# A change to a kernel

A Trainium2 kernel in raw Bass. Each change is traced through the code before it is run; then its result is given, and at the end why.

## The inputs

From the reference program:

~~~python
D_MODEL = 1024
BATCH = 1
SEQ = 1024
DEPTH = 1
SB_HEADS = 8
SB_HEAD_DIM = D_MODEL // SB_HEADS
SB_WIDTH = SB_HEADS * SB_HEAD_DIM
SB_BLOCK = 128
HG_HEADS = 8
HG_KEY_DIM = 128
HG_VAL_DIM = D_MODEL // HG_HEADS
HG_KEY_WIDTH = HG_HEADS * HG_KEY_DIM
HG_VAL_WIDTH = HG_HEADS * HG_VAL_DIM
HG_CHUNK = 64
N_BRANCHES = 2
RMS_EPS = 1e-6
IN_WIDTHS = (SB_WIDTH, SB_WIDTH, SB_WIDTH, SB_WIDTH,
             HG_KEY_WIDTH, HG_KEY_WIDTH, HG_VAL_WIDTH, HG_VAL_WIDTH,
             N_BRANCHES * D_MODEL)
IN_WIDTH = sum(IN_WIDTHS)
kernel_name = "hybrid_stickbreak_hgrn2_gated"
_drawn_inputs = setup_inputs
def setup_inputs(seed: int = 0) -> dict:
    key = jax.random.key(seed)
    ks = jax.random.split(key, 11)
    f32 = jnp.float32
    x = jax.random.normal(ks[0], (BATCH, SEQ, D_MODEL), f32)
    norm_g = 1.0 + 0.02 * jax.random.normal(ks[1], (DEPTH, D_MODEL), f32)
    w_in = jax.random.normal(ks[2], (DEPTH, D_MODEL, IN_WIDTH), f32) * D_MODEL ** -0.5
    b_gate = 0.1 * jax.random.normal(ks[3], (DEPTH, N_BRANCHES * D_MODEL), f32)
    lb_logits = 0.5 * jax.random.normal(ks[4], (DEPTH + 1, HG_HEADS, HG_KEY_DIM), f32)
    hg_norm_g = 1.0 + 0.02 * jax.random.normal(ks[5], (DEPTH, HG_HEADS, HG_VAL_DIM), f32)
    w_sb_proj = jax.random.normal(ks[6], (DEPTH, SB_WIDTH, D_MODEL), f32) * SB_WIDTH ** -0.5
    w_hg_proj = jax.random.normal(ks[7], (DEPTH, HG_VAL_WIDTH, D_MODEL), f32) * HG_VAL_WIDTH ** -0.5
    w_out = jax.random.normal(ks[8], (DEPTH, D_MODEL, D_MODEL), f32) * D_MODEL ** -0.5
    final_norm_g = 1.0 + 0.02 * jax.random.normal(ks[9], (D_MODEL,), f32)
    return {"x": x, "norm_g": norm_g, "w_in": w_in, "b_gate": b_gate, "lb_logits": lb_logits,
            "hg_norm_g": hg_norm_g, "w_sb_proj": w_sb_proj, "w_hg_proj": w_hg_proj,
            "w_out": w_out, "final_norm_g": final_norm_g}
def setup_inputs(seed=0):
    import zlib
    import numpy as np
    out = dict(_drawn_inputs(seed))
    spreads = {}
    factors = {'norm_g': 4.786,
     'b_gate': 4.224,
     'lb_logits': 3.246,
     'hg_norm_g': 8.0,
     'final_norm_g': 2.849}
    for name, (base, spread) in spreads.items():
        noise = np.random.default_rng([zlib.crc32(name.encode()), seed]).standard_normal(out[name].shape)
        drawn = base * np.exp(spread * noise) if base else spread * noise
        out[name] = __import__('jax').numpy.asarray(drawn.astype(out[name].dtype))
    for name, factor in factors.items():
        out[name] = (out[name] * factor).astype(out[name].dtype)
    return out
~~~

## The kernel

This version passes the check below. Parts that the changes do not touch are left out, as marked.

~~~python
from contextlib import ExitStack
import concourse.bass as bass
from concourse import mybir
F32 = mybir.dt.float32
F32R = mybir.dt.float32r
I32 = mybir.dt.int32
ACT = mybir.ActivationFunctionType
ALU = mybir.AluOpType
P = 128
D = 1024
S = 1024
KT = D // P
NT = S // P
HEADS = 8
HALF = S // 2
QUAD = KT // 2
# ... lines 17 to 21 left out
MASKED = 5
IDENT_MADE = 2
SPARED_MADE = 6
CONSTANTS = SPARED_MADE + 2 * MASKED
SB_Q, SB_K, SB_V, SB_Z, HG_Q, HG_F, HG_I, HG_Z, GATES = range(9)
# ... lines 27 to 33 stand in the diff
FIRST_BLOCKS = ((0, 0), (1, 0), (0, 1), (1, 1))
SPLITS_BEFORE = {s: max(SPLIT_ORDER.index(t) for t in range(s + 1)) + 1 for s in range(PRODUCTS)}
RAW_T7, RAW_T5, RAW_T6, RAW_T4 = range(1, 5)
HEAD_PAIRS = ((SB_Q, SB_K), (SB_V, SB_Z), (HG_Q, HG_F), (HG_I, HG_Z))
QK_PAIR, VZ_PAIR, QF_PAIR, IZ_PAIR, GATE_PAIR = range(5)
N_HEAD_PAIRS = HEADS * len(HEAD_PAIRS)
N_GATE_PANELS = 2 * D // P
N_GATE_PAIRS = N_GATE_PANELS // 2
N_PAIRS = N_HEAD_PAIRS + N_GATE_PAIRS
POINTS = 4 * PRODUCTS
PAIR_POINTS = 2 * PRODUCTS
# ... lines 45 to 53 left out
OSB_TIMES_Z = {2: (0,), 3: (2, 3), 4: (1,), 5: (4,), 6: (5,), 7: (6, 7)}
OSB_GATED = {3: (0,), 4: (2, 3), 5: (1,), 6: (4,), 7: (5, 6, 7)}
OSB_ORDER = (0, 2, 3, 1, 4, 5, 6, 7)
HG_PANEL0 = KT
OUT_PANEL0 = 2 * KT
OUT_COLUMNS = (2, 3, 0, 1, 4, 5, 6, 7)
# ... lines 60 to 71 left out
def need(engine, semaphore, value):
    if isinstance(value, int) and value <= 0:
        return
    engine.wait_ge(semaphore, value)
def products_before(n, s):
# ... lines 77 to 83 stand in the diff
    with ctx:
        def sem(name):
            return ctx.enter_context(nc.semaphore(name))
        KB = 1024
        BLOCK = 4 * KB
# ... lines 89 to 92 left out
        a_hi = [place(f"a_hi{s}", s * OPERAND, [QUAD, HALF], F32R) for s in range(PRODUCTS)]
        a_lo = [place(f"a_lo{s}", s * OPERAND + 8 * KB, [QUAD, HALF], F32R) for s in range(PRODUCTS)]
# ... lines 95 to 98 left out
        raw_s2 = place("raw_s2", P6 * OPERAND + 8 * KB, [QUAD, HALF])
        a21_hi = place("a21_hi", P3 * OPERAND, [QUAD, HALF], F32R)
        a21_lo = place("a21_lo", P3 * OPERAND + 8 * KB, [QUAD, HALF], F32R)
        W = PRODUCTS * OPERAND
# ... lines 103 to 108 left out
        w_hi = place("w_hi", W + 8 * KB, [4, KT, P], F32R)
        w_lo = place("w_lo", W + 24 * KB, [4, KT, P], F32R)
# ... lines 111 to 153 left out
        lb = place("lb", at + 256, [HEADS])
        one_m_lb = place("one_m_lb", at + 288, [HEADS])
# ... lines 156 to 161 left out
        raw_s4 = raw_a12
# ... lines 163 to 169 left out
        osb_hi = tiles("osb_hi", lambda e: own_tile(e, 0), F32R)
        osb_lo = tiles("osb_lo", lambda e: own_tile(e, 1), F32R)
# ... lines 172 to 175 left out
        OHG = OPERAND
        ohg_hi = tiles("ohg_hi", lambda e: OHG + 2 * e * BLOCK, F32R)
        ohg_lo = tiles("ohg_lo", lambda e: OHG + (2 * e + 1) * BLOCK, F32R)
# ... lines 179 to 194 left out
        banks = ctx.enter_context(nc.psum_tensor("banks", [P, 8, HALF], F32))
        pj = [banks[:, 0, :], banks[:, 1, :]]
# ... lines 197 to 206 left out
        const_made = sem("const_made")
# ... lines 208 to 224 left out
        lb_step = sem("lb_step")
# ... lines 226 to 230 left out
        product_done = sem("product_done")
        block_taken = sem("block_taken")
        first_taken = sem("first_taken")
        p1_copied = sem("p1_copied")
# ... lines 235 to 247 left out
        v_made = sem("v_made")
# ... lines 249 to 285 left out
        osb_split = sem("osb_split")
# ... lines 287 to 289 left out
        ohg_split = sem("ohg_split")
        panel_loaded = [sem("panel_loaded0"), sem("panel_loaded1")]
        panel_hi = sem("panel_hi")
        panel_ready = sem("panel_ready")
        panel_done = sem("panel_done")
        gate_loaded = [sem("gate_loaded0"), sem("gate_loaded1")]
        gated = sem("gated")
# ... lines 297 to 311 left out
        def halfs(t, b):
            return t[:, b * HALF:(b + 1) * HALF]
# ... lines 314 to 456 left out
        def _(pool):
# ... lines 458 to 468 left out
            for level in range(MASKED):
                size = 1 << level
                pairs = P // 2 // size
# ... lines 472 to 492 left out
            def split(n, order, s, raw):
                place_in = order.index(s) + 1
                pool.wait_ge(hi_ready, PRODUCTS * n + place_in)
                tt(part_of(b_lo, s), raw, part_of(b_hi, s).bitcast(F32), ALU.subtract).then_inc(w_ready, 1)
# ... lines 497 to 504 left out
            def sum_t4(n, raw=w_raw):
                pool.wait_ge(raw_sum, 4 * n + RAW_T6)
                tt(part_of(b_sum, P4), raw_block(1, 0, raw), t2[:, :, :].rearrange("p k e -> p (k e)"), ALU.subtract).then_inc(raw_sum, 1)
            def freed(n, s):
                pool.wait_ge(product_done, products_before(n - 1, s))
            t2_flat = t2[:, :, :].rearrange("p k e -> p (k e)")
            for i, (rows, panel) in enumerate(FIRST_BLOCKS):
                pool.wait_ge(hi_ready, i + 1)
                hi, lo = first_weights(rows, panel)
                tt(lo.rearrange("p k e -> p (k e)"), raw_block(rows, panel), hi.rearrange("p k e -> p (k e)").bitcast(F32),
                   ALU.subtract).then_inc(w_ready, 1 if i < 3 else 4)
            for k in range(QUAD):
                pool.wait_ge(a_ready, k + 1)
                pool.wait_ge(xn_ready, QUAD + k + 1)
                tt(raw_a11[:, k, :], a_hi[P1][:, k, :].bitcast(F32), a_lo[P1][:, k, :].bitcast(F32), ALU.add).then_inc(a_back, 1)
            def second_low(rows, panel, made):
                pool.wait_ge(hi_ready, PRODUCTS + made)
                hi, lo = second_weights(rows, panel)
# ... lines 523 to 528 left out
            tt(flat(raw_a12), flat(a_hi[P2]).bitcast(F32), flat(a_lo[P2]).bitcast(F32), ALU.add).then_inc(a_back, 1)
            pool.wait_ge(first_rows_done, 1)
            second_low(*FIRST_BLOCKS[3], 4)
            def prepare(n, raw=w_raw, loaded=w_loaded, count=None):
                pool.wait_ge(loaded, 32 * n if count is None else count)
# ... lines 534 to 556 left out
            def split_panel(t, hi, lo):
                pool.wait_ge(panel_hi, t + 1)
                nc.gpsimd.tensor_tensor(lo, w_raw[:, t % 2, :, :], hi.bitcast(F32), ALU.subtract).then_inc(panel_ready, 1)
            for t in range(HG_PANEL0 + KT - 1):
                if t < 2:
                    pool.wait_ge(product_done, PRODUCTS * (N_PAIRS - 1) + (P7 if t == 0 else P2) + 1)
                split_panel(t, w_hi[:, t % 2, :, :], w_lo[:, t % 2, :, :])
            for e in range(KT):
                if e == 2:
                    split_panel(LAST_HG_PANEL, w_hi[:, 1, :, :], w_lo[:, 1, :, :])
                hi, lo = out_weights(OUT_COLUMNS[e])
                split_panel(out_panel(e), hi, lo)
        @block.scalar
        def _(act):
            def copy(dst, src):
                return nc.scalar.activation(dst, src, ACT.Copy)
            act.wait_ge(const_made, IDENT_MADE)
# ... lines 574 to 597 left out
            def split(n, s, raw=w_raw, loaded=w_loaded, count=None):
                if made_by(s):
                    act.wait_ge(raw_sum, 4 * n + made_by(s))
                else:
                    act.wait_ge(loaded, 32 * n if count is None else count)
                act.wait_ge(product_done, products_before(n - 1, s))
                copy(part_of(b_hi, s), raw_operand(s, raw)).then_inc(hi_ready, 1)
            def first_high(k):
                act.wait_ge(xT_done, k + 1)
                nc.scalar.activation(a_hi[P1 if k < QUAD else P2][:, k % QUAD, :], xT_bank(k), ACT.Copy,
                                     scale=ng[:, k:k + 1]).then_inc(a_hi_ready, 1)
            def second_high(k):
                act.wait_ge(xT_done, KT + k + 1)
                hi = a21_hi if k < QUAD else a_hi[P4]
                nc.scalar.activation(hi[:, k % QUAD, :], xT_bank(KT + k), ACT.Copy, scale=ng[:, k:k + 1]).then_inc(a2_hi_ready, 1)
            def take_first(i, done):
                act.wait_ge(product_done, done)
                copy(first_out[:, i, :], banks[:, i % 2 if i in (0, 3) else 1 - i % 2, :]).then_inc(first_copied, 1)
# ... lines 616 to 622 stand in the diff
            load_small(0, KT, norm_g[0].rearrange("(k p) -> k p", p=P))
            load_small(KT, KT, lb_logits[0])
            load_small(2 * KT, KT, lb_logits[1])
            load_small(3 * KT, KT, hg_norm_g[0])
# ... lines 627 to 655 left out
            sum_high(P6, raw_s2, s2_made)
            sum_high(P5, raw_s1, s1_made)
            take_first(1, 3)
            take_first(3, PRODUCTS)
# ... lines 660 to 662 left out
            copy(q_hi[:, :], first_out[:, 0:2, :].rearrange("p a n -> p (a n)")).then_inc(q_hi_ready, 1)
            for t in SPLIT_ORDER[:2]:
                split(2, t)
            def take_second(tokens, panel, done):
# ... lines 667 to 680 stand in the diff
            def take_c11(n, dst):
                copy(halfs(dst, 0), pair_bank(n, P1)).then_inc(first_taken, 1)
            def copy_p1(pair, n):
                act.wait_ge(product_done, PRODUCTS * n + 1)
                act.wait_ge(block_taken, 5 * n - 2)
                copy(u3[:, :], pair_bank(pair, P1)).then_inc(p1_copied, 1)
            def pair_point(pair, n, p, next_raw=(), last=False):
                if p == 1:
                    split(n, P4)
                    copy_p1(pair, n)
                following = {6: P1, 7: P7, 9: P6, 10: P5, 11: P2, 12: P3}
                if p in following and not last:
                    split(n + 1, following[p], *next_raw)
            def k_split(h):
                act.wait_ge(block_taken, 5 * (4 * h) + 4)
                copy(k_hi[:, :], k_raw[:, :]).then_inc(k_hi_ready, 1)
            def q_split(h):
                act.wait_ge(block_taken, 5 * (4 * h) + 5)
                act.wait_ge(first_taken, 4 * h + 1)
# ... lines 700 to 704 left out
            def take_turned(h, j, part):
                g = turn_group(j, part)
                first = 4 * part
# ... lines 708 to 720 left out
            def finish_sb(h, b):
                act.wait_ge(pv_done, 8 * h + 4 * b + 4)
                copy(halfs(o_sb, b), attended).then_inc(sb_taken, 1)
            def attend_hg(a, u):
# ... lines 725 to 738 left out
                if u == 11:
                    act.wait_ge(ho_done, a + 1)
                    for b in range(2):
                        nc.scalar.activation(halfs(scT, b), halfs(hb, b), ACT.Square).then_inc(sq_done, 1)
                        nc.scalar.activation(halfs(sq_hi, b), halfs(hb, b), ACT.Square).then_inc(sq_hi_ready, 1)
                if u == 12:
                    act.wait_ge(hn_done, a + 1)
                    for b in range(2):
                        nc.scalar.activation(halfs(scT, b), (turned, attended)[b], ACT.Sqrt, bias=EPS).then_inc(rms_done, 1)
            def high_part(h, i):
                hi, raw, made = ((qk_hi, scT, 1), (pair_hi, pair_raw, 2), (quad_hi, quad_raw, 4))[i]
                act.wait_ge(product_made, 4 * h + made)
                nc.scalar.activation(hi[:, :], raw[:, :], ACT.Copy, scale=float(P)).then_inc(part_hi, 1)
            def first_half(h, attend):
                a = h - 1
                for u in range(POINTS):
# ... lines 755 to 757 left out
                    if u == 9:
                        act.wait_ge(product_done, PRODUCTS * n + P2 + 1)
                        need(act, sb_stored, 16 * h)
                        take_c11(pair, q_raw)
                    if u == PAIR_POINTS + 9:
                        act.wait_ge(product_done, PRODUCTS * n + P2 + 1)
# ... lines 764 to 774 left out
            def second_half(h):
                for u in range(POINTS):
# ... lines 777 to 781 left out
                    if u == 9:
                        act.wait_ge(product_done, PRODUCTS * n + P2 + 1)
                        need(act, hg_stored, 16 * h)
                        take_c11(pair, hq)
                    if u == PAIR_POINTS + 9:
                        act.wait_ge(product_done, PRODUCTS * n + P2 + 1)
# ... lines 788 to 798 left out
                    if u == 13:
                        act.wait_ge(block_taken, 5 * (4 * h + 2) + 4)
                        nc.scalar.activation(forget[:, :], forget[:, :], ACT.Sigmoid).then_inc(hf_sig, 1)
                        act.wait_ge(hf_sig, h + 1)
                        nc.scalar.activation(forget[:, :], forget[:, :], ACT.Identity, scale=one_m_lb[:, bass.ds(h, 1)],
                                             bias=lb[:, bass.ds(h, 1)]).then_inc(forget_ready, 1)
                        act.wait_ge(forget_ready, h + 1)
                        nc.scalar.activation(hk[:, :], forget[:, :], ACT.Identity, scale=-1.0, bias=1.0).then_inc(hk_ready, 1)
                    if u == 15:
                        act.wait_ge(block_taken, 5 * (4 * h + 2) + 5)
                        act.wait_ge(first_taken, 4 * h + 3)
# ... lines 810 to 819 left out
            def finish_gate(g):
                act.wait_ge(block_taken, 5 * (N_HEAD_PAIRS + g) + 5)
# ... lines 822 to 825 left out
            def osb_sigmoid(e):
                act.wait_ge(osb_times_z, OSB_ORDER.index(e) + 1)
                nc.scalar.activation(osb_z[e][:, :], osb_z[e][:, :], ACT.Sigmoid).then_inc(osb_sig_done, 1)
            def osb_high(e):
                act.wait_ge(osb_gated, OSB_ORDER.index(e) + 1)
                copy(osb_hi[e][:, :], osb_raw[e][:, :]).then_inc(osb_hi_ready, 1)
            def fetch_ohg(e):
                act.dma_start(ohg_raw[e][:, :], ohg_d[e]).then_inc(ohg_loads(e)[0], 16)
                act.dma_start(z_in[e % 2][:, :], hz_d[e]).then_inc(ohg_loads(e)[0], 16)
# ... lines 835 to 837 left out
            def split_panel(t, hi):
                act.wait_ge(panel_loaded[t % 2], 16 * (t // 2) + 16)
                copy(hi, w_raw[:, t % 2, :, :]).then_inc(panel_hi, 1)
            for g in range(N_GATE_PAIRS):
# ... lines 842 to 844 left out
                for p in range(PAIR_POINTS):
# ... lines 846 to 853 left out
                    if p == 9:
                        act.wait_ge(product_done, done + P2 + 1)
# ... lines 856 to 859 left out
                        make_gate(g, 0, slice(0, HALF), pair_bank(n, P1)).then_inc(first_taken, 1)
                    if p == 12:
                        act.wait_ge(block_taken, 5 * n + 4)
                        make_gate(g, 1, slice(0, S), gate_out[1][:, :]).then_inc(gate_made[1], 1)
                    for e in OSB_FETCHED.get((g, p), ()):
# ... lines 865 to 869 left out
                        if e == 6:
                            act.wait_ge(product_done, done + P1 + 1)
                        fetch_osb(e)
                    if p == 9:
                        for e in OSB_TIMES_Z.get(g, ()):
                            osb_sigmoid(e)
                    if p == 7 and not final:
                        for e in OSB_GATED.get(g, ()):
# ... lines 878 to 880 left out
                    if final and p == 8:
                        split_panel(0, w_hi[:, 0, :, :])
            def fetch_gate(t):
                for b in range(2):
                    if t > 0:
                        act.wait_ge(gated, 2 * (t - 1) + b + 1)
# ... lines 887 to 902 stand in the diff
                if t + 2 < KT:
                    act.wait_ge(ohg_step, 2 * t + 1)
                    act.wait_ge(ohg_sig_done, t + 1)
                    fetch_ohg(t + 2)
            t = HG_PANEL0 + KT - 3
            act.wait_ge(panel_done, 2 * t)
            split_panel(t + 1, w_hi[:, (t + 1) % 2, :, :])
            split_panel(out_panel(0), out_weights(OUT_COLUMNS[0])[0])
            fetch_gate(t + 1)
            split_panel(out_panel(1), out_weights(OUT_COLUMNS[1])[0])
            act.wait_ge(panel_done, 2 * t + 2)
            split_panel(LAST_HG_PANEL, w_hi[:, 1, :, :])
            fetch_gate(t + 2)
            act.wait_ge(panel_done, 2 * t + 4)
            split_panel(out_panel(2), out_weights(OUT_COLUMNS[2])[0])
            act.wait_ge(panel_done, 4 * KT)
            for e in range(3, KT):
                split_panel(out_panel(e), out_weights(OUT_COLUMNS[e])[0])
            act.wait_ge(panel_ready, OUT_PANEL0 + KT)
# ... lines 922 to 934 left out
        def _(dve):
# ... lines 936 to 938 left out
            def scale_x(first, n):
                for i in range(first, first + n):
                    dve.wait_ge(rms_x, i + 1)
                    v.reciprocal(rstd[:, i:i + 1], rstd[:, i:i + 1]).then_inc(rstd_ready, 1)
                    dve.wait_ge(rstd_ready, i + 1)
                    v.tensor_scalar(x_tok[:, i, :], x_tok[:, i, :], rstd[:, i:i + 1], None, ALU.mult).then_inc(xn_ready, 1)
            def low_part(s, k, g, made):
                dve.wait_ge(a_hi_ready, made)
                v.scalar_tensor_tensor(out=a_lo[s][:, k % QUAD, :], in0=xT_bank(g), scalar=ng[:, k:k + 1],
                                       in1=a_hi[s][:, k % QUAD, :].bitcast(F32), op0=ALU.mult, op1=ALU.subtract).then_inc(a_ready, 1)
            def second_low(k):
                dve.wait_ge(a2_hi_ready, k + 1)
                hi, lo = (a21_hi, a21_lo) if k < QUAD else (a_hi[P4], a_lo[P4])
                v.scalar_tensor_tensor(out=lo[:, k % QUAD, :], in0=xT_bank(KT + k), scalar=ng[:, k:k + 1],
                                       in1=hi[:, k % QUAD, :].bitcast(F32), op0=ALU.mult, op1=ALU.subtract).then_inc(a2_ready, 1)
            def from_bank(dst, k, other, op):
                return v.scalar_tensor_tensor(out=dst[:, k % QUAD, :], in0=xT_bank(KT + k), scalar=ng[:, k:k + 1],
                                              in1=other[:, k % QUAD, :], op0=ALU.mult, op1=op)
            def make_s3(k):
                dve.wait_ge(a_back, k + 1)
                from_bank(raw_s3, k, raw_a11, ALU.subtract).then_inc(s3_made, 1)
# ... lines 960 to 969 stand in the diff
            dve.wait_ge(small_ready, 1)
            tt(lb_low, lb_low, lb_high, ALU.subtract).then_inc(lb_step, 1)
            second_low(0)
            make_s3(0)
# ... lines 974 to 983 left out
            for k in range(QUAD, KT):
                dve.wait_ge(s3_made, k - QUAD + 1)
                from_bank(raw_s2, k, raw_s3, ALU.add).then_inc(s2_made, 1)
            for k in range(QUAD, KT):
                dve.wait_ge(a_raw_ready, k - QUAD + 1)
                from_bank(raw_s1, k, raw_a21, ALU.add).then_inc(s1_made, 1)
            dve.wait_ge(s2_made, QUAD)
            low_sum(P7, raw_s3, 1)
            dve.wait_ge(a_back, QUAD + 1)
            tt(flat(raw_s4), flat(raw_a12), flat(raw_s2), ALU.subtract).then_inc(s4_made, 1)
            dve.wait_ge(s4_made, 1)
            low_sum(P6, raw_s2, 2)
            dve.wait_ge(k_hi_ready, 1)
            tt(k_lo[:, :], first_out[:, 2:4, :].rearrange("p a n -> p (a n)"), k_hi[:, :].bitcast(F32), ALU.subtract).then_inc(qk_split, 1)
# ... lines 998 to 1007 stand in the diff
                    dve.wait_ge(block_taken, 5 * n + taken)
                tt(dst, bank, other, ALU.add).then_inc(block_taken, 1)
            def take_u2(pair, n):
                dve.wait_ge(p1_copied, n + 1)
                take(n, 0, P6 + 1, u2[:, :], pair_bank(pair, P6), u3[:, :])
            def take_u3(pair, n):
                take(n, 1, P7 + 1, u3[:, :], pair_bank(pair, P7), u2[:, :])
            def take_c22(pair, n, h=None):
                second = {QK_PAIR: k_raw, VZ_PAIR: z_out, QF_PAIR: forget, IZ_PAIR: z_out}
                if pair < GATE_PAIR:
                    dst = second[pair]
                else:
                    dst = gate_out[1]
                if pair == VZ_PAIR:
                    need(dve, z_stored, 32 * h)
                if pair == IZ_PAIR:
                    dve.wait_ge(z_stored, 32 * h + 16)
                take(n, 2, P5 + 1, halfs(dst, 1), pair_bank(pair if pair < GATE_PAIR else n, P5), u3[:, :])
# ... lines 1026 to 1045 left out
            def weigh(h, j):
# ... lines 1047 to 1049 left out
                last = v.tensor_tensor_scan(own, own, spared[:, ::-1], 1.0, ALU.mult, ALU.max)
                if j:
                    last.then_inc(own_done, 1)
                    dve.wait_ge(own_done, 7 * h + j)
                    others = kappa[j % 2][:, S - n:S - P][:, ::-1]
# ... lines 1055 to 1061 stand in the diff
            def grow(m):
                size = 1 << (m - 1)
                pairs = S // (2 * size)
                def pairs_of(t):
                    return t[:, :].rearrange("p (c two b) -> p c two b", two=2, b=size)
                even, odd = (pairs_of(forget)[:, :, z, 0:1] for z in range(2))
                q_odd, k_even = pairs_of(hq)[:, :, 1, :], pairs_of(hk)[:, :, 0, :]
                tt(q_odd, q_odd, even.broadcast_to([P, pairs, size]), ALU.mult).then_inc(grown, 1)
                tt(k_even, k_even, odd.broadcast_to([P, pairs, size]), ALU.mult).then_inc(grown, 1)
                return even, odd
            def multiply_totals(a, m, even, odd):
                dve.wait_ge(grown, 14 * a + 2 * m)
                total = chunk_total[:, :].unsqueeze(2) if m == LEVELS else even
                tt(total, even, odd, ALU.mult).then_inc(decayed, 1)
            def product(out_, q, k):
                tt(out_, q, k, ALU.mult).then_inc(product_made, 1)
            def low_products(h, i):
                hi, lo, raw = ((qk_hi, qk_lo, scT), (pair_hi, pair_lo, pair_raw), (quad_hi, quad_lo, quad_raw))[i]
                dve.wait_ge(part_hi, 3 * h + i + 1)
                v.scalar_tensor_tensor(out=lo[:, :], in0=raw[:, :], scalar=float(P), in1=hi[:, :].bitcast(F32),
                                       op0=ALU.mult, op1=ALU.subtract).then_inc(sums_ready, 1)
            def make_hq(h):
                dve.wait_ge(hq_sig, h + 1)
                tt(hq[:, :], hq[:, :], scT[:, :], ALU.mult).then_inc(hq_ready, 1)
            def prepare_scores(h):
# ... lines 1087 to 1089 left out
                tt(hq[:, :], hq[:, :], forget[:, :], ALU.mult).then_inc(decayed, 1)
# ... lines 1091 to 1103 left out
            def take_quads(a, b, bank, taken):
                dst = halfs(scT, b).rearrange("p (n i f) -> p n i f", n=NT // 2, f=4)[:, :, :, 2:4]
                src = bank.rearrange("p (key n i query) -> p key n i query", key=2, n=NT // 2, query=2)
                for key in range(2):
                    dve.wait_ge(const_made, CONSTANTS)
# ... lines 1109 to 1112 left out
            def take_scores(a):
                for n in range(1, 5):
                    dve.wait_ge(hs_done, TAKEN * a + n)
                tt(scT[:, :].rearrange("p (n t) -> p n t", n=NT), hb.rearrange("p (n t) -> p n t", n=NT),
                   ident[:, :].unsqueeze(1).broadcast_to([P, NT, P]), ALU.mult).then_inc(hs_taken, 1)
                dve.wait_ge(const_made, CONSTANTS)
# ... lines 1119 to 1122 left out
                take_quads(a, 1, turned, 2)
            def take_rest_of_quads(a):
                for n in range(5, 7):
                    dve.wait_ge(hs_done, TAKEN * a + n)
# ... lines 1127 to 1137 stand in the diff
                    dve.wait_ge(const_made, CONSTANTS)
                    dve.wait_ge(hs_taken, TAKEN * a + TAKEN_AT.get(u - 1, 6))
                    for first in range(0, P, 32):
                        rows = slice(first, first + 32)
                        last = v.copy_predicated(chunks[rows, :, rows].rearrange("p n (i two b) -> p n i two b", two=2, b=size)[:, :, :, 1, :],
                                                 level_mask[rows, u - 1, first // 2:first // 2 + 16].bitcast(I32).rearrange("p (i b) -> p i b", b=size)
                                                 .unsqueeze(1).broadcast_to([32, NT, 16 // size, size]),
                                                 half[rows, 0:NT * 16].rearrange("p (n i b) -> p n i b", n=NT, b=size))
                    last.then_inc(hs_taken, TAKEN_AT[u] - TAKEN_AT.get(u - 1, 6))
                multiply_totals(a, u, even, odd)
            def carry_states(a):
                dve.wait_ge(kv_done, a + 1)
                dve.wait_ge(decayed, 8 * a + 8)
                for n in range(NT - 1):
# ... lines 1152 to 1154 left out
                    else:
                        dve.wait_ge(state_step, 7 * a + n)
                        v.scalar_tensor_tensor(out=new, in0=hk[:, (n - 1) * P:n * P], scalar=chunk_total[:, n:n + 1],
                                               in1=kv, op0=ALU.mult, op1=ALU.add).then_inc(state_step, 1)
            def take_output(a):
                for b in range(2):
                    dve.wait_ge(sq_hi_ready, 2 * a + b + 1)
                    tt(halfs(sq_lo, b), halfs(scT, b), halfs(sq_hi, b).bitcast(F32), ALU.subtract).then_inc(sq_split, 1)
                for b in range(2):
                    v.tensor_scalar(halfs(hq, b), halfs(hb, b), hgn[:, bass.ds(a, 1)], None, ALU.mult).then_inc(on_done, 1)
            def invert(a, i):
                dve.wait_ge(rms_done, 2 * a + i // 2 + 1)
                v.reciprocal(quarter(scT, i), quarter(scT, i)).then_inc(recip_done, 1)
            def normalize(a):
                dve.wait_ge(recip_done, 4 * a + 4)
                dve.wait_ge(on_done, 2 * a + 2)
                tt(hq[:, :], hq[:, :], scT[:, :], ALU.mult).then_inc(hg_norm, 1)
            def first_half(h, n, pairs, attend):
                a = h - 1
                qk = pairs[0] == QK_PAIR
                parts = [(pair if pair < GATE_PAIR else i) for i, pair in enumerate(pairs)]
                if attend:
                    take_scores(a)
                    take_rest_of_quads(a)
# ... lines 1179 to 1186 stand in the diff
                take_c12(pairs[0], n)
                if attend:
                    take_level(a, 6)
                take_c21(pairs[0], n, h)
                if attend:
                    take_level(a, 7)
# ... lines 1193 to 1200 left out
                take_c22(pairs[1], n + 1, h)
                if attend:
                    take_output(a)
                take_c12(pairs[1], n + 1)
                if attend:
                    invert(a, 0)
                take_c21(pairs[1], n + 1, h)
# ... lines 1208 to 1222 stand in the diff
                take_c22(QF_PAIR, n, h)
                weigh(h, 4)
                take_c12(QF_PAIR, n)
                weigh(h, 5)
# ... lines 1227 to 1235 left out
                take_c22(IZ_PAIR, n + 1, h)
                prepare_quads(h)
                low_products(h, 1)
                low_products(h, 2)
                take_c12(IZ_PAIR, n + 1)
# ... lines 1241 to 1247 stand in the diff
                second_half(i + 1, True)
            dve.wait_ge(pv_done, 8 * HEADS)
            dve.wait_ge(z_stored, 32 * HEADS)
            def osb_multiply(e):
                dve.wait_ge(*osb_loads(e))
                tt(osb_raw[e][:, :], osb_raw[e][:, :], osb_z[e][:, :], ALU.mult).then_inc(osb_times_z, 1)
            def osb_gate(e):
                dve.wait_ge(osb_sig_done, OSB_ORDER.index(e) + 1)
                tt(osb_raw[e][:, :], osb_raw[e][:, :], osb_z[e][:, :], ALU.mult).then_inc(osb_gated, 1)
            def osb_low(e):
                dve.wait_ge(osb_hi_ready, OSB_ORDER.index(e) + 1)
                tt(osb_lo[e][:, :], osb_raw[e][:, :], osb_hi[e][:, :].bitcast(F32), ALU.subtract).then_inc(osb_split, 1)
            def split_ohg(e):
                raw, z = ohg_raw[e][:, :], z_in[e % 2][:, :]
                dve.wait_ge(*ohg_loads(e))
                tt(raw, raw, z, ALU.mult).then_inc(ohg_step, 1)
                dve.wait_ge(ohg_step, 2 * e + 1)
                dve.wait_ge(ohg_sig_done, e + 1)
                tt(raw, raw, ohg_sig[e][:, :], ALU.mult).then_inc(ohg_step, 1)
                dve.wait_ge(ohg_step, 2 * e + 2)
                v.tensor_copy(ohg_hi[e][:, :], raw).then_inc(ohg_hi_ready, 1)
                dve.wait_ge(ohg_hi_ready, e + 1)
                tt(ohg_lo[e][:, :], raw, ohg_hi[e][:, :].bitcast(F32), ALU.subtract).then_inc(ohg_split, 1)
            a = HEADS - 1
            n = N_HEAD_PAIRS
            take_scores(a)
# ... lines 1274 to 1281 stand in the diff
            take_level(a, 6)
            take_c21(GATE_PAIR, n)
            take_level(a, 7)
            n += 1
# ... lines 1286 to 1289 left out
            take_c22(GATE_PAIR, n)
            take_output(a)
            take_c12(GATE_PAIR, n)
            for i in range(3):
                invert(a, i)
            dve.wait_ge(gate_stored[0], 16)
            take_c21(GATE_PAIR, n)
            invert(a, 3)
            normalize(a)
            for g in range(2, N_GATE_PAIRS):
                n += 1
                last_pair = g == N_GATE_PAIRS - 1
                take_u2(n, n)
                for e in OSB_GATED.get(g, ())[:1 if last_pair else None]:
# ... lines 1304 to 1313 stand in the diff
                    for e in OSB_TIMES_Z[g]:
                        osb_multiply(e)
                take_c12(GATE_PAIR, n)
                if last_pair:
# ... lines 1318 to 1322 left out
                take_c21(GATE_PAIR, n)
            def gate_sb(t, b):
                dve.wait_ge(panel_done, 2 * t + b + 1)
                dve.wait_ge(gate_loaded[b], 16 * t + 16)
                tt(halfs(y_sum[:, t, :], b), pj[b], gate_in[:, b, :], ALU.mult).then_inc(gated, 1)
# ... lines 1328 to 1336 stand in the diff
                    dve.wait_ge(panel_done, 2 * KT + 2 * t + b + 1)
                    dve.wait_ge(gate_loaded[b], 16 * (KT + t) + 16)
                    tt(gate_in[:, b, :], pj[b], gate_in[:, b, :], ALU.mult).then_inc(y_part, 1)
                    dve.wait_ge(y_part, 2 * t + b + 1)
                    y = halfs(y_sum[:, t, :], b)
                    tt(y, y, gate_in[:, b, :], ALU.add).then_inc(gated, 1)
                    dve.wait_ge(gated, 2 * KT + 2 * t + b + 1)
                    v.tensor_copy(halfs(y_hi[t], b), y).then_inc(y_hi_ready, 1)
                    dve.wait_ge(y_hi_ready, 2 * t + b + 1)
                    tt(halfs(y_lo[t], b), y, halfs(y_hi[t], b).bitcast(F32), ALU.subtract).then_inc(y_ready, 1)
            dve.wait_ge(x_again_in, 16 * NT)
            dve.wait_ge(y_ready, 2 * KT)
            def last_norm(i):
# ... lines 1350 to 1352 left out
                for cols in (cols for tile, cols in NORM_PIECES if tile == i):
                    v.scalar_tensor_tensor(out=res[:, i, cols], in0=res[:, i, cols], scalar=rstd[:, i:i + 1], in1=fg[:, cols],
                                           op0=ALU.mult, op1=ALU.mult).then_inc(normed, 1)
            dve.wait_ge(fg_in, 16)
            for g in range(2 * NT):
# ... lines 1358 to 1360 left out
                tt(res[:, i, cols], out_bank(g), x_again[:, i, cols], ALU.add).then_inc(res_ready, 1)
                if g == NT:
                    dve.wait_ge(left_done, NT)
                    v.tensor_scalar(left_ss[:, :], left_ss[:, :], 1.0 / D, EPS, ALU.mult, ALU.add).then_inc(left_mean, 1)
# ... lines 1365 to 1367 left out
        def _(pe):
            mm = nc.tensor.matmul
            pe.wait_ge(const_made, IDENT_MADE)
# ... lines 1371 to 1379 left out
            def product_waits(n, s):
                if s == P1:
                    pe.wait_ge(w_ready, PRODUCTS * n + 1)
                if s == P6:
                    pe.wait_ge(w_ready, PRODUCTS * n + SPLITS_BEFORE[P6])
                    need(pe, first_taken, n)
                if s == P7:
                    pe.wait_ge(w_ready, PRODUCTS * n + SPLITS_BEFORE[P7])
                    need(pe, block_taken, 5 * (n - 1) + 4)
                if s == P5:
                    pe.wait_ge(w_ready, PRODUCTS * n + SPLITS_BEFORE[P5])
                    pe.wait_ge(block_taken, 5 * n)
                if s == P2:
                    pe.wait_ge(w_ready, PRODUCTS * n + SPLITS_BEFORE[P2])
                    pe.wait_ge(block_taken, 5 * n + 1)
                if s == P3:
                    pe.wait_ge(w_ready, PRODUCTS * n + SPLITS_BEFORE[P3])
                    pe.wait_ge(block_taken, 5 * n + 3)
                if s == P4:
                    pe.wait_ge(w_ready, PRODUCTS * n + SPLITS_BEFORE[P4])
            def project(parity, n, p):
# ... lines 1401 to 1404 left out
                if p % 2 == 1:
                    last.then_inc(product_done, 1)
# ... lines 1407 to 1443 left out
            def attend_hg(a, u):
# ... lines 1445 to 1447 left out
                if u == 0:
# ... lines 1449 to 1453 left out
                    sum_up(halfs(hb, 1), halfs(qk_hi, 1), halfs(qk_lo, 1)).then_inc(hs_done, 1)
# ... lines 1455 to 1457 left out
                    sum_up(turned, halfs(quad_hi, 1), halfs(quad_lo, 1)).then_inc(hs_done, 2)
# ... lines 1459 to 1506 left out
            def turn_inputs(a):
                pe.wait_ge(block_taken, 5 * (4 * a + 3) + 5)
                pe.wait_ge(first_taken, 4 * a + 4)
# ... lines 1510 to 1551 left out
            def first_block(tokens, panel, k, weights=first_weights, bank=None):
                bank = banks[:, panel if bank is None else bank, :]
                hi, lo = weights(k // QUAD, panel)
# ... lines 1555 to 1558 left out
                for z, (w, t) in enumerate(((hi, h_hi), (hi, h_lo), (lo, h_hi))):
                    last = mm(bank, w[:, k % QUAD, :], t[:, k % QUAD, :], start=k == 0 and z == 0, stop=k == KT - 1 and z == 2,
                              skip_group_check=True)
# ... lines 1562 to 1571 left out
            last.then_inc(product_done, 1)
# ... lines 1573 to 1582 left out
            last.then_inc(product_done, 1)
            for k in range(KT):
# ... lines 1585 to 1588 left out
                if k == KT - 1:
                    last.then_inc(product_done, 1)
# ... lines 1591 to 1596 left out
                    pe.wait_ge(s3_made, k)
                    pe.wait_ge(a_raw_ready, k)
                    turn_second(5 + k)
            last.then_inc(product_done, 4)
            for i, ((tokens, panel), bank) in enumerate(SECOND_BLOCKS.items()):
# ... lines 1602 to 1615 stand in the diff
            with pe.Fori(0, HEADS - 1) as i:
                first_half(i + 1)
                second_half(i + 1)
            for g in range(N_GATE_PAIRS):
                for p in range(PAIR_POINTS):
# ... lines 1621 to 1650 stand in the diff
                c, i = g // NT, g % NT
                hi, lo = (w_hi, w_lo) if c == 0 else (wo_hi, wo_lo)
                dst = out_bank(g)[:, first * P:(first + n) * P].rearrange("p (g e) -> p g e", g=n)
                for k in range(KT):
                    for z, (y, w) in enumerate(((y_hi, hi), (y_lo, hi), (y_hi, lo))):
                        last = mm(dst, tile(y[k], i), w[:, first:first + n, k, :], start=k == 0 and z == 0, stop=k == KT - 1 and z == 2)
# ... lines 1657 to 1660 left out
            pe.wait_ge(panel_ready, OUT_PANEL0 + 4)
            for g in range(2):
                out_group(g, 0, 2).then_inc(out_done, 1)
            for g in range(2, 2 * NT):
                if g == NT // 2:
                    pe.wait_ge(y_ready, 2 * KT)
                if g == NT:
                    pe.wait_ge(panel_ready, OUT_PANEL0 + KT)
# ... lines 1669 to 1682 left out
~~~

## The check

Each version is built for the chip and then run in the instruction-level simulator with its race detector on. The run must end, and the outputs must be finite and agree with the reference within bounds. A version can fail by a data race, a semaphore race, a deadlock, NaN or inf, wrong values, a read of memory that it has not written, or a refusal by the build. The simulator fills memory that was never written with NaN and refuses most reads of bytes that still belong to an earlier tile.

## Change 1, to the kernel above

~~~diff
--- before.py
+++ after.py
@@ -27,7 +27,7 @@
 P1, P6, P7, P5, P2, P3, P4 = range(7)
 PRODUCTS = 7
 PAIR_BANKS = ((0, 1, 2, 3), (1, 0, 3, 2))
-SECOND_BLOCKS = {(1, 0): 4, (1, 1): 5, (0, 0): 6, (0, 1): 7}
+SECOND_BLOCKS = {(1, 0): 4, (0, 0): 5, (1, 1): 2, (0, 1): 3}
 SPLIT_ORDER = (P1, P7, P6, P5, P2, P3, P4)
 FIRST_SUM = 9
 SMALL_AT = 3 * P
@@ -77,7 +77,7 @@
     if isinstance(n, int) and n == 0:
         return PRODUCTS
     if isinstance(n, int) and n == 1:
-        return {P2: PRODUCTS + 3, P3: PRODUCTS + 3, P4: 2 * PRODUCTS, P6: PRODUCTS}.get(s, 1)
+        return {P2: PRODUCTS + 2, P3: PRODUCTS + 2, P4: 2 * PRODUCTS, P6: PRODUCTS}.get(s, 1)
     return PRODUCTS * n + s + 1
 def build(nc, x, norm_g, w_in, b_gate, lb_logits, hg_norm_g, w_sb, w_hg, w_out, final_g, out):
     ctx = ExitStack()
@@ -616,7 +616,7 @@
             def sum_high(s, raw, made):
                 act.wait_ge(made, QUAD if s != P3 else 1)
                 if s == P3:
-                    act.wait_ge(product_done, PRODUCTS + 2)
+                    act.wait_ge(product_done, PRODUCTS + 3)
                 copy(flat(a_hi[s]), flat(raw)).then_inc(s_hi_ready, 1)
             def load_small(row, n, src):
                 act.dma_start(small_rows[row:row + n, :], src).then_inc(small_in, 16)
@@ -667,14 +667,14 @@
                 act.wait_ge(product_done, PRODUCTS + done)
                 return copy(halfs((turn_in, z_out)[panel], tokens), banks[:, SECOND_BLOCKS[tokens, panel], :])
             take_second(1, 0, 1).then_inc(p1_copied, 2)
+            take_second(0, 0, 2).then_inc(first_taken, 2)
+            for t in SPLIT_ORDER[2:4]:
+                split(2, t)
             act.wait_ge(qk_split, 2)
-            take_second(1, 1, 2).then_inc(block_taken, 5)
+            take_second(1, 1, 3).then_inc(block_taken, 5)
             sum_high(P3, raw_s4, s4_made)
             act.wait_ge(lb_step, 1)
             nc.scalar.activation(lb[:, :], lb_low, ACT.Sigmoid).then_inc(lb_step, 1)
-            for t in SPLIT_ORDER[2:4]:
-                split(2, t)
-            take_second(0, 0, 3).then_inc(first_taken, 2)
             for t in SPLIT_ORDER[4:-1]:
                 split(2, t)
             take_second(0, 1, PRODUCTS).then_inc(block_taken, 5)
@@ -887,16 +887,18 @@
                     else:
                         act.wait_ge(raw_sum, 4 * N_PAIRS)
                     act.dma_start(gate_in[:, b, :], halfs(gate_d[t], b)).then_inc(gate_loaded[b], 16)
+            split_panel(1, w_hi[:, 1, :, :])
             fetch_gate(0)
+            fetch_ohg(0)
             finish_gate(N_GATE_PAIRS - 1)
             for i in range(2):
                 act.wait_ge(gate_stored[i], 16 * N_GATE_PAIRS)
             act.wait_ge(product_done, PRODUCTS * N_PAIRS)
-            fetch_ohg(0)
             fetch_ohg(1)
             for t in range(HG_PANEL0 + KT - 4 + 1):
                 need(act, panel_done, 2 * t)
-                split_panel(t + 1, w_hi[:, (t + 1) % 2, :, :])
+                if t > 0:
+                    split_panel(t + 1, w_hi[:, (t + 1) % 2, :, :])
                 if t < KT:
                     gate_ohg(t)
                 fetch_gate(t + 1)
@@ -960,10 +962,9 @@
             def low_sum(s, raw, made):
                 dve.wait_ge(s_hi_ready, made)
                 tt(flat(a_lo[s]), flat(raw), flat(a_hi[s]).bitcast(F32), ALU.subtract).then_inc(s_ready, 1)
-            scale_x(0, 3)
+            scale_x(0, 4)
             dve.wait_ge(small_turned, 1)
             v.tensor_copy(small[:, :], xT_bank(KT - 1)[:, SMALL_AT:SMALL_AT + 6 * KT]).then_inc(small_ready, 1)
-            scale_x(3, 1)
             for k in range(KT):
                 low_part(P1 if k < QUAD else P2, k, k, k + 1)
             scale_x(4, 4)
@@ -998,10 +999,6 @@
             dve.wait_ge(q_hi_ready, 1)
             tt(q_lo[:, :], first_out[:, 0:2, :].rearrange("p a n -> p (a n)"), q_hi[:, :].bitcast(F32), ALU.subtract).then_inc(qk_split, 1)
             low_sum(P5, raw_s1, 3)
-            low_sum(P3, raw_s4, 4)
-            dve.wait_ge(lb_step, 2)
-            v.tensor_scalar(one_m_lb[:, :], lb[:, :], -1.0, 1.0, ALU.mult, ALU.add).then_inc(lb_step, 1)
-            dve.wait_ge(lb_step, 3)
             def take(n, taken, products, dst, bank, other):
                 dve.wait_ge(product_done, PRODUCTS * n + products)
                 if taken:
@@ -1055,7 +1052,10 @@
                     last = v.tensor_tensor_scan(others, others, others, kappa[j % 2][:, S - P:S - P + 1], ALU.mult, ALU.min)
                 last.then_inc(w_done, 1)
             def differences(h):
-                dve.wait_ge(block_taken, 5 * (4 * h + 1) + 5)
+                if isinstance(h, int) and h == 0:
+                    dve.wait_ge(p1_copied, 2)
+                else:
+                    dve.wait_ge(block_taken, 5 * (4 * h + 1) + 5)
                 dve.wait_ge(first_taken, 4 * h + 2)
                 tt(v_diff[:, 1:S], turn_in[:, 1:S], turn_in[:, 0:S - 1], ALU.subtract).then_inc(v_made, 1)
                 v.tensor_copy(v_diff[:, 0:1], turn_in[:, 0:1]).then_inc(v_made, 1)
@@ -1127,11 +1127,13 @@
                 even, odd = grow(2)
                 take_quads(a, 0, halfs(hb, 0), 4)
                 multiply_totals(a, 2, even, odd)
-            def take_level(a, u):
+            def take_level(a, u, between=None):
                 size = 1 << (u - 1)
                 dve.wait_ge(hs_done, TAKEN * a + u + 4)
                 dve.wait_ge(decayed, 8 * a + u)
                 even, odd = grow(u)
+                if between is not None:
+                    between()
                 half = halfs(hb, (u + 1) % 2)
                 chunks = scT[:, :].rearrange("p (n t) -> p n t", n=NT)
                 if size < 32:
@@ -1179,8 +1181,9 @@
                 take_u2(parts[0], n)
                 take_u3(parts[0], n)
                 if attend:
-                    take_level(a, 3)
-                take_c22(pairs[0], n, h)
+                    take_level(a, 3, lambda: take_c22(pairs[0], n, h))
+                else:
+                    take_c22(pairs[0], n, h)
                 if attend:
                     take_level(a, 4)
                     take_level(a, 5)
@@ -1208,15 +1211,16 @@
                 if qk:
                     differences(h)
                 if attend:
-                    for i in range(1, 4):
-                        invert(a, i)
+                    invert(a, 1)
+                    invert(a, 2)
             def second_half(h, attended_before):
                 n = 4 * h + 2
-                if attended_before:
-                    normalize(h - 1)
                 weigh(h, 0)
                 weigh(h, 1)
                 take_u2(QF_PAIR, n)
+                if attended_before:
+                    invert(h - 1, 3)
+                    normalize(h - 1)
                 weigh(h, 2)
                 take_u3(QF_PAIR, n)
                 weigh(h, 3)
@@ -1241,7 +1245,10 @@
                 take_c21(IZ_PAIR, n + 1, h)
             dve.wait_ge(const_made, CONSTANTS)
             differences(0)
-            dve.wait_ge(const_made, SPARED_MADE)
+            low_sum(P3, raw_s4, 4)
+            dve.wait_ge(lb_step, 2)
+            v.tensor_scalar(one_m_lb[:, :], lb[:, :], -1.0, 1.0, ALU.mult, ALU.add).then_inc(lb_step, 1)
+            dve.wait_ge(lb_step, 3)
             second_half(0, False)
             with dve.Fori(0, HEADS - 1) as i:
                 first_half(i + 1, 4 * i + 4, (QK_PAIR, VZ_PAIR), True)
@@ -1274,8 +1281,7 @@
             take_rest_of_quads(a)
             take_u2(n, n)
             take_u3(n, n)
-            take_level(a, 3)
-            take_c22(GATE_PAIR, n)
+            take_level(a, 3, lambda: take_c22(GATE_PAIR, n))
             take_level(a, 4)
             take_level(a, 5)
             take_c12(GATE_PAIR, n)
@@ -1304,10 +1310,12 @@
                     osb_gate(e)
                 take_u3(n, n)
                 if not last_pair:
-                    for e in OSB_TIMES_Z[g]:
-                        osb_multiply(e)
+                    osb_multiply(OSB_TIMES_Z[g][0])
                 dve.wait_ge(gate_stored[1], 16 * g)
                 take_c22(GATE_PAIR, n)
+                if not last_pair:
+                    for e in OSB_TIMES_Z[g][1:]:
+                        osb_multiply(e)
                 for e in OSB_GATED.get(g, ())[:1 if last_pair else None]:
                     osb_low(e)
                 if last_pair:
@@ -1328,9 +1336,9 @@
             for t in range(KT):
                 if t > 0:
                     split_ohg(t - 1)
+                gate_sb(t, 0)
                 if t == KT - 1:
                     split_ohg(t)
-                gate_sb(t, 0)
                 gate_sb(t, 1)
             for t in range(KT):
                 for b in range(2):
@@ -1602,14 +1610,14 @@
                 if i == 0:
                     pe.wait_ge(w_ready, PRODUCTS + 2)
                     pe.wait_ge(s3_made, QUAD)
-                if i == 1:
+                if i == 2:
                     pe.wait_ge(w_ready, 2 * PRODUCTS)
-                if i == 2:
                     pe.wait_ge(s1_made, QUAD)
                 for k in range(KT):
                     last = first_block(tokens, panel, k, second_weights, bank)
                 last.then_inc(product_done, 1 if i < 3 else 4)
-            pe.wait_ge(block_taken, 5)
+            pe.wait_ge(p1_copied, 2)
+            pe.wait_ge(first_taken, 2)
             pe.wait_ge(s_ready, 4)
             pe.wait_ge(const_made, CONSTANTS)
             second_half(0)
@@ -1621,30 +1629,38 @@
                     project(g, N_HEAD_PAIRS + g, p)
                     if g < 2:
                         hg_pieces(HEADS - 1, PAIR_POINTS * g + p)
+            def branch_tile(b, c, k, hi, lo):
+                for z, (w, o) in enumerate(((w_hi, hi), (w_hi, lo), (w_lo, hi))):
+                    last = mm(pj[b], w[:, c, k, :], halfs(o[k], b), start=k == 0 and z == 0, stop=k == KT - 1 and z == 2,
+                              skip_group_check=True)
+                return last
             def branch_panel(t, c, first, hi, lo, panel=None, by_tile=False):
                 pe.wait_ge(panel_ready, t + (first + 1) if panel is None else panel + 1)
                 for b in range(2):
-                    if isinstance(t, int) and t + first == 0:
-                        pe.wait_ge(block_taken, 5 * N_PAIRS - 4)
-                        if b == 1:
-                            pe.wait_ge(first_taken, N_PAIRS)
-                    else:
-                        pe.wait_ge(gated, 2 * t + (2 * first + b - 1))
+                    pe.wait_ge(gated, 2 * t + (2 * first + b - 1))
                     for k in range(KT):
                         if by_tile and b == 0:
-                            pe.wait_ge(osb_split, max(OSB_ORDER.index(i) for i in range(k + 1)) + 1)
-                        for z, (w, o) in enumerate(((w_hi, hi), (w_hi, lo), (w_lo, hi))):
-                            last = mm(pj[b], w[:, c, k, :], halfs(o[k], b), start=k == 0 and z == 0, stop=k == KT - 1 and z == 2)
+                            pe.wait_ge(ohg_split, k + 1)
+                        last = branch_tile(b, c, k, hi, lo)
                     last.then_inc(panel_done, 1)
-            branch_panel(0, 0, 0, osb_hi, osb_lo, by_tile=True)
+            pe.wait_ge(panel_ready, 1)
+            pe.wait_ge(block_taken, 5 * N_PAIRS - 4)
+            pe.wait_ge(first_taken, N_PAIRS)
+            for k in range(KT):
+                pe.wait_ge(osb_split, max(OSB_ORDER.index(i) for i in range(k + 1)) + 1)
+                for b in range(2):
+                    last = branch_tile(b, 0, k, osb_hi, osb_lo)
+                    if k == KT - 1:
+                        last.then_inc(panel_done, 1)
             branch_panel(1, 1, 0, osb_hi, osb_lo)
             with pe.Fori(0, KT // 2 - 1) as i:
                 branch_panel(2 * i + 2, 0, 0, osb_hi, osb_lo)
                 branch_panel(2 * i + 3, 1, 0, osb_hi, osb_lo)
-            pe.wait_ge(ohg_split, KT)
-            with pe.Fori(0, KT // 2 - 1) as i:
-                branch_panel(2 * i, 0, KT, ohg_hi, ohg_lo)
-                branch_panel(2 * i + 1, 1, KT, ohg_hi, ohg_lo)
+            branch_panel(0, 0, KT, ohg_hi, ohg_lo, by_tile=True)
+            branch_panel(1, 1, KT, ohg_hi, ohg_lo)
+            with pe.Fori(0, KT // 2 - 2) as i:
+                branch_panel(2 * i + 2, 0, KT, ohg_hi, ohg_lo)
+                branch_panel(2 * i + 3, 1, KT, ohg_hi, ohg_lo)
             branch_panel(KT - 2, 0, KT, ohg_hi, ohg_lo)
             branch_panel(KT - 1, 1, KT, ohg_hi, ohg_lo, LAST_HG_PANEL)
             def out_group(g, first, n):
~~~

### Trace

1. The diff, in order:
   - `SECOND_BLOCKS` is reordered to banks 4, 5, 2, 3, and `products_before` for n=1 gives P2 and P3 PRODUCTS+2.
   - ACT: `sum_high(P3)` waits for PRODUCTS+3. `take_second(0,0)` and the P6 and P5 splits move before `qk_split`.
   - ACT tail: `split_panel(1)` and `fetch_ohg(0)` move earlier.
   - DVE set-up: `scale_x(0, 4)` is made whole. `low_sum(P3)` and `one_m_lb` move after `differences(0)`, which now waits for `p1_copied` 2. One `const_made` wait goes.
   - DVE loop: `take_level(.., between)` runs `take_c22` inside. `invert(3)` and `normalize` move after `take_u2(QF)`.
   - DVE gates: part of `osb_multiply` moves after `take_c22`, and `gate_sb(7,0)` goes before `split_ohg(7)`.
   - PE: the waits of the second blocks change, and `block_taken` 5 becomes `p1_copied` 2 with `first_taken` 2. The first branch panel goes tile by tile, and the first hg panel waits per `ohg_split`.

2. Banks of the second blocks. Block i=0 writes bank 4 and i=1 bank 5, after `s3_made` QUAD. Blocks i=2 and i=3 write banks 2 and 3, after `w_ready` 14 and `s1_made` QUAD. Could an xT bank still be read? `turn_second(5+k)` after `s3_made` k suggests six rotating banks, with slabs 4 to 7 outside banks 4 and 5, since the old code wrote those without `s1_made`. Slabs 4 to 7 are last read by `raw_s1`, so banks 2 and 3 are covered. Bank 5 at i=1 no longer waits for `w_ready` 14. `s3_made` QUAD covers the DVE reads of slab 3 that are printed; the maker of `a_raw_ready` is left out. Nothing printed reads bank 5 later.

3. Weights and operands of those blocks. The order is now (1,0), (0,0), (1,1), (0,1). Panel 0 ends at product_done 7+2=9. The old value PRODUCTS+3 was exactly the end of panel 0 in the old order, so P2 and P3 hold panel 0 and 9 is right. The a21 tiles share slot P3 and serve tokens 1, whose last block is third: 7+3=10, the new wait of `sum_high(P3)`. Block i=1 needs only panel 0's weights, ready at `w_ready` 9, already waited for at i=0. These counts agree.

4. Hand-over to `second_half(0)`. PE waits for `p1_copied` 2 (bank 4 read) and `first_taken` 2 (bank 5 read). Banks 2 and 3 are read by the takes that raise `block_taken` to 5 and 10. For n=2, P7 waits for 5*(1)+4=9 and P5 for 10; as increments come in fives, both need the second take. P1 and P6 use banks 0 and 1, whose `take_first` reads precede on ACT, a strict FIFO by the Trainium skill's PSUM page. The dropped `block_taken` wait therefore leaves no bank uncovered.

5. Does ACT stall before (1,1)? Splits P6 and P5 wait for `raw_sum` from Pool and product counts 7 and 1. Pool's last second weight needs hi_ready 11, given by ACT earlier. PE's i=2 needs Pool and DVE only. `hi_ready` keeps its order P1, P7, P6, P5, P2, P3. No cycle is found.

6. `differences(0)` reads `turn_in` only; its two halves are written by takes (1,0) and (0,0), the two semaphores now waited for. `s_ready` 4 comes later from DVE, and `differences(0)` waits for nothing of `second_half`. Could `v_diff` cover `raw_s4`, still to be read by `low_sum(P3)`? The placement is left out. The removed `SPARED_MADE` wait (6) is weaker than `CONSTANTS` (16) just above. `scale_x(3,1)` needs only `rms_x` 4, in its printed form free of `small_ready`.

7. `take_level(3)` with c22 inside. Could PE need level 3's `hs_taken` before P5? Level 3 uses half 0 of `hb`, level 4 half 1, level 5 half 0 again. PE's level 5 needs `grow(4)`, which already stood after c22 in the old order, so level 5 sits after P5 on PE. `grow(3)` still runs before c22, so level 4's operands are not delayed. `block_taken` order u2, u3, c22, c12, c21 is unchanged.

8. `normalize` after `take_u2(QF)`. It needs `recip_done` 4a+4, and `invert(3)` comes just before it. ACT overwrites `hq` at u=9 only after `hg_stored` 16*h, and P6 for n needs `first_taken` n and weights, not the norm. `scT` is refilled by the hq sigmoid after c21 of QF, later on DVE. The suspicion of an early overwrite closes there.

9. ACT's early `split_panel(1)`. It writes W+12 to W+16 KiB. Pool's waits (w_lo 0 after P7, w_lo 1 after P2) fit 2 KiB weight parts with `b_hi` from W+8 and `b_lo` from W+22 KiB, so this region is `b_hi` of P7 and P5. ACT has already waited at p=9 for P2+1=5 products. The counter runs 0, 1, then t=1 makes panel 2 after panel_done 2: unchanged. Whether the load of panel 1 stands behind a gate store on its queue is left out.

10. `fetch_ohg(0)` no longer follows the gate stores, c21 and the last product. Its source, head 0, is long stored: ACT waited for `hg_stored` 16*7. Its destinations `ohg_raw[0]` and `z_in[0]` are placed in left-out lines; only e=0 moved, while e=1 keeps the waits. This remains open, with no printed conflict.

11. PE tail. Panel 0 holds two open groups, pj[0] and pj[1], in different banks, so `start` in one leaves the other's bits alone by the skill's PSUM page. Both bank-free waits stand before the loop. `panel_done` rises to 1 and 2 at k=7. Panel 1 waits for gated 1 and 2. For hg panel 0 the waits are gated 15 and 16: 15 comes from `gate_sb(7,0)`, now before `split_ohg(7)`, which gives `ohg_split` 8. `gate_sb(7,1)` needs panel_done 16, from sb panel 7, already issued. The Fori(0, 2) covers panels 2 to 5, then 6 and 7: eight in all.

12. `osb_multiply` keeps its order within each g, so ACT's `osb_times_z` index waits still name the right tile. c22 waits for P5, an old store and DVE's own `take_u3`.

13. Weighing: every count that can be formed agrees, and no cycle appears. The riskiest new access is the write of banks 2 and 3, closed by `s1_made` QUAD before it and by `block_taken` 9 and 10 after it. Left-out placements of `ohg_raw[0]` and `v_diff` keep a data race as the main alternative. The forecast is a pass.

Verdict before the run: it passes the check (chance of passing: 73 in 100).

### Result

The version passed the check. It also gave the right result on a Trainium2 chip.

## Why change 1 passed

A near version failed with a data race:

~~~text
PsumBankConflict: PSUM bank conflict (core 0): PE WRITE(banks) and the earlier Activation READ(banks) both use PSUM bank 7, partitions 0-31, and nothing orders them: the earlier instruction is Activation instruction #71 and engine PE is only synchronized with Activation instructions through #67.
Prior Instruction I-1108 : ACT Activation out=[dt.float32@z_out_80_set:[[1024, 128], [1, 512]]] in=[dt.float32@banks_set+3584:[[4096, 128], [1, 512]], 0, 1, 0] func=ActivationFunctionType.Copy  update:S[block_taken]+=5
[cut]
~~~

From that version to this one:

~~~diff
--- before.py
+++ after.py
@@ -28,5 +28,5 @@
 PRODUCTS = 7
 PAIR_BANKS = ((0, 1, 2, 3), (1, 0, 3, 2))
-SECOND_BLOCKS = {(1, 0): 4, (0, 0): 5, (1, 1): 6, (0, 1): 7}
+SECOND_BLOCKS = {(1, 0): 4, (0, 0): 5, (1, 1): 2, (0, 1): 3}
 SPLIT_ORDER = (P1, P7, P6, P5, P2, P3, P4)
 FIRST_SUM = 9
@@ -1617,5 +1617,6 @@
                     last = first_block(tokens, panel, k, second_weights, bank)
                 last.then_inc(product_done, 1 if i < 3 else 4)
-            pe.wait_ge(block_taken, 5)
+            pe.wait_ge(p1_copied, 2)
+            pe.wait_ge(first_taken, 2)
             pe.wait_ge(s_ready, 4)
             pe.wait_ge(const_made, CONSTANTS)
~~~

It holds because the second blocks no longer leave data in banks 6 and 7. Blocks (1,0) and (0,0) use banks 4 and 5, and PE now waits for `p1_copied` 2 and `first_taken` 2, which their takes raise. Blocks (1,1) and (0,1) use banks 2 and 3. The waits `block_taken, 5 * (n - 1) + 4` at P7 and `5 * n` at P5 give 9 and 10 for n=2, and increments come in fives, so both need the take of (0,1).

The near version kept (0,1) in bank 7. The message names its read: `z_out` from bank 7, `block_taken+=5`, Activation #71. Counting back over splits P3 and P2 and the Sigmoid, #67 is likely `sum_high(P3, ...)`, which reaches PE through `s_ready` 4. The racing PE write is not named; it is likely the turning of `v_diff` early in `second_half(0)`, in left-out lines.

In the kernel before the change, `differences(0)` waited for `block_taken` 10, so anything PE did after `v_made` followed that read. Change 1 lowered that wait to `p1_copied` 2. The deciding rule, from the message: a PE write to a bank must be ordered after another engine's read of it. The Trainium skill's PSUM page also makes such overlap a hardware error.

The trace in hindsight. The forecast was right. Step 4 decided it: banks 4 and 5 by `p1_copied` 2 and `first_taken` 2, banks 2 and 3 by `block_taken` 9 and 10. Step 6 recorded the new wait of `differences(0)` but not that the old `block_taken` 10 also carried an order to PE. Step 2's six rotating banks, step 4's banks for P1, P6, P7 and P5, and the open placements in steps 6 and 10 rested on left-out lines. The simulator pass settles for its run that `v_diff` and `ohg_raw[0]` raised no race there; the chip run gave the right result.

To carry over. When a wait on one engine is weakened, list which other engines got their order through that engine's later increments, and check each PSUM bank whose last read was covered only that way. Moving the data to banks whose next writer waits for the read itself closes it.
